# A change to a kernel

A Trainium2 kernel in raw Bass. Each change is traced through the code before it is run; then its result is given, and at the end why.

## The inputs

From the reference program:

~~~python
D_MODEL = 1024
BATCH = 1
SEQ = 256
DEPTH = 1
NORM_EPS = 1e-6
N_BRANCHES = 4
BRANCH_WIDTH = 512
D_FF = 4 * D_MODEL
Q_BLOCK = 128
DN_HEADS = 4
DN_HEAD_DIM = 128
DN_CONV = 4
DN_CHUNK = 64
MLA_HEADS = 4
MLA_Q_RANK = 256
MLA_KV_RANK = 128
MLA_NOPE = 128
MLA_ROPE = 64
MLA_V = 128
MLA_QK_DIM = MLA_NOPE + MLA_ROPE
ROPE_THETA = 10000.0
SG_GROUPS = 4
SG_GROUP_DIM = 128
SG_CHUNK = 128
FOX_HEADS = 4
FOX_HEAD_DIM = 128
IN_SPLITS = (
    3 * DN_HEADS * DN_HEAD_DIM,
    DN_HEADS * DN_HEAD_DIM,
    DN_HEADS,
    DN_HEADS,
    MLA_Q_RANK,
    MLA_KV_RANK,
    MLA_ROPE,
    SG_GROUPS * SG_GROUP_DIM,
    SG_GROUPS * SG_GROUP_DIM,
    3 * FOX_HEADS * FOX_HEAD_DIM,
    FOX_HEADS,
    N_BRANCHES * D_MODEL,
)
D_IN = sum(IN_SPLITS)
DEPTH_2 = 2
PLE_DIM = 256
N_EVEN = (DEPTH_2 + 1) // 2
N_ODD = DEPTH_2 // 2
SSD_HEADS = 16
SSD_HEAD_DIM = 64
SSD_INNER = SSD_HEADS * SSD_HEAD_DIM
SSD_GROUPS = 2
SSD_HPG = SSD_HEADS // SSD_GROUPS
SSD_STATE = 128
def setup_inputs(seed=0):
    out = dict(first_inputs(seed))
    for name, value in second_inputs(seed + 1).items():
        if name != "x":
            out[name + "_2"] = value
    return out
def setup_inputs(seed=0):
    import zlib
    import numpy as np
    out = dict(_drawn_inputs(seed))
    spreads = {}
    factors = {'mla_q_norm_g': 5.233,
     'mla_kv_norm_g': 3.37,
     'mla_qk_q_g': 5.053,
     'mla_qk_k_g': 5.242,
     'fox_q_norm_g': 4.035,
     'fox_k_norm_g': 4.323,
     'ssd_conv_b_2': 8.0,
     'ssd_d_2': 47.886,
     'ssd_norm_w_2': 200.0,
     'b_qkv_2': 8.0,
     'attn_sinks_2': 8.0,
     'b_o_2': 5.099,
     'b_ple_gate_2': 8.0,
     'dn_a_log': 32.6,
     'sg_v_norm_g': 3.476,
     'dn_dt_bias': 8.0,
     'dn_out_norm_g': 3.189}
    for name, (base, spread) in spreads.items():
        noise = np.random.default_rng([zlib.crc32(name.encode()), seed]).standard_normal(out[name].shape)
        drawn = base * np.exp(spread * noise) if base else spread * noise
        out[name] = jnp.asarray(drawn.astype(out[name].dtype))
    for name, factor in factors.items():
        out[name] = (out[name] * factor).astype(out[name].dtype)
    return out
~~~

## The kernel

This version passes the check below. Parts that the changes do not touch are left out, as marked.

~~~python
from contextlib import ExitStack
import numpy as np
import concourse.bass as bass
from concourse import mybir
F32 = mybir.dt.float32
F32R = mybir.dt.float32r
I32 = mybir.dt.int32
ACT = mybir.ActivationFunctionType
ALU = mybir.AluOpType
AX_X = mybir.AxisListType.X
P = 128
TOK = 256
NT = TOK // P
D = 1024
KD = D // P
# ... lines 16 to 19 left out
W = 512
# ... lines 21 to 23 left out
IN_SIZES = (3 * W, W, DN_H, DN_H, MLA_QR, MLA_KVR, ROPE, W, W, 3 * W, DN_H, 4 * D)
# ... lines 25 to 29 left out
DFF2 = ((8 * D + 3 * 256 - 1) // (3 * 256)) * 256
KF2 = DFF2 // P
PLE = 256
AH, AKV, AD = 16, 4, 64
M_XBC, M_DT, M_B = D, D + XBC, D + XBC + SSD_H
M_C, M_H = M_B + D, M_B + 2 * D
ALPHA = 4 ** 0.25
ZA, ZB = 336, 344
UK = 2
RAW = 5
# ... lines 40 to 47 stand in the diff
    if width == SSD_H + ZA:
        return (c0, SSD_H), (0, ZA)
    return ((c0, width),)
def gemm_plan():
    g = []
    for j, n in enumerate(("dq", "dk", "dv")):
        g.append((n, "w_in", KD, O_DN + j * W, W, "F"))
    g.append(("abc", "w_in", KD, O_A, ABC + DN_H, "T"))
    g.append(("z", "w_in", KD, O_Z, W, "T"))
    for j, n in enumerate(("fq", "fk", "fv")):
        g.append((n, "w_in", KD, O_FOX + j * W, W, "T"))
    g.append(("sv", "w_in", KD, O_SV, W, "T"))
    g.append(("su", "w_in", KD, O_SU, W, "F"))
    def gates(i):
        for c in range(2):
            g.append((f"gate{i}_{c}", "w_in", KD, O_GATE + i * D + c * W, W, "T"))
    def branch(i):
        for c in range(2):
            g.append((f"br{i}_{c}", f"w_branch{i}", 4, c * W, W, "T"))
    gates(0)
    branch(0)
    for j in range(2):
        g.append((f"uq{j}", "mla_w_uq", 2, j * 2 * QK, 2 * QK, "T"))
    for j in range(2):
        g.append((f"ukv{j}", "mla_w_ukv", 1, j * W, W, "T"))
# ... lines 73 to 75 left out
    for c in range(2):
        g.append((f"wo{c}", "w_out", KD, c * W, W, "T"))
    for c in range(DFF // W):
        g.append((f"f1_{c}", "w_ff1", KD, c * W, W, "F"))
    for c in range(2):
        g.append((f"f2_{c}", "w_ff2", DFF // P, c * W, W, "T"))
    for c in range(3):
        if c == 2:
            g.append(("dt", "w_in_mix", KD, M_DT, SSD_H + ZA, "T"))
        g.append((f"xbc{c}", "w_in_mix", KD, M_XBC + c * W, W, "F"))
    for c in range(2):
        g.append((f"mz{c}", "w_in_mix", KD, ZA + c * ZB, ZB, "T"))
    for c in range(2):
        for n, o in (("sc", M_C), ("sh", M_H), ("sb", M_B)):
            g.append((f"{n}{c}", "w_in_mix", KD, o + c * W, W, "F"))
    for part, k0 in (("a", KD), ("b", 0)):
        for c in range(2):
# ... lines 93 to 100 stand in the diff
                for c in range(2):
                    g.append((f"ao{c}{part}", "w_o", kt, c * W, W, "T", k0))
        for c in range(2):
            g.append((f"pw{i}_{c}", f"w_ple{i}", 2, c * W, W, "T"))
        for c in range(-(-DFF2 // W)):
            w = min(W, DFF2 - c * W)
            g.append((f"fg{i}_{c}", f"w_gate{i}", KD, c * W, w, "F"))
            g.append((f"fu{i}_{c}", f"w_up{i}", KD, c * W, w, "F"))
        for c in range(2):
            g.append((f"fd{i}_{c}", f"w_down{i}", KF2, c * W, W, "T"))
        for c in range(2):
            g.append((f"pg{i}_{c}", f"w_pgate{i}", KD, c * W, W, "T"))
    chunks, units, left = {}, [], [0, 0]
    for n, (name, w, kt, c0, width, mode, *k0) in enumerate(g):
        first, k0 = len(units), k0[0] if k0 else 0
        for k in range(0, kt, UK):
            units.append((w, k0 + k, min(UK, kt - k), c0, width))
        if name not in PARTIAL:
# ... lines 119 to 121 left out
TURNS = (("x1", KD), ("oa", 4), ("cqkv", 3), ("merged", KD), ("x2", KD), ("x3", KD), ("p0", 2), ("y", KD),
         ("x4", KD), ("x5", KD), ("x6", KD), ("p1", 2), ("x7", KD), ("x8", KD))
HALVES = 4
def turn_plan():
    plan, at = {}, 0
# ... lines 127 to 132 left out
def const_table():
    i = np.arange(P)
    same = (i[:, None] // 64) == (i[None, :] // 64)
    parts = {
# ... lines 137 to 140 left out
        "ident": np.eye(P),
# ... lines 142 to 156 left out
    at, cols = 0, []
# ... lines 158 to 161 left out
    return np.ascontiguousarray(np.concatenate(cols, axis=1))
# ... lines 163 to 170 left out
    out, at = {}, 0
# ... lines 172 to 175 left out
def build(nc, a, out):
    chunks, units = gemm_plan()
    turns = turn_plan()
# ... lines 179 to 183 left out
    with ctx:
# ... lines 185 to 191 left out
        X = sb("X", [P, NT, D])
        XThi = sb("XThi", [P, KD, TOK], F32R)
        XTlo = sb("XTlo", [P, KD, TOK], F32R)
# ... lines 195 to 201 left out
        rs = sb("rs", [P, 16])
# ... lines 203 to 213 left out
        ident = con("ident")
# ... lines 215 to 227 left out
        attn_sum2 = sb("attn_sum2", [P, 2, 4, 2])
# ... lines 229 to 292 left out
        PThi = sb("PThi", [P, 2, TOK], F32R)
        PTlo = sb("PTlo", [P, 2, TOK], F32R)
# ... lines 295 to 300 left out
        moments = sb("moments", [P, NT, 2])
# ... lines 302 to 307 left out
        lnr = sb("lnr", [P, 5, D])
        pin = sb("pin", [P, NT, PLE])
# ... lines 310 to 339 left out
        bo = sb("bo", [P, D], where=m5)
# ... lines 341 to 358 left out
        pm = ctx.enter_context(nc.psum_tensor("pm", [P, 4, BANK], F32))
# ... lines 360 to 367 left out
        S = {n: sem(n) for n in names}
# ... lines 369 to 378 left out
        def begun(name, n):
            return chunks[name][1] + n
# ... lines 381 to 412 left out
        def _(sp_):
            sp_.dma_start(X[:, 0, :], a["x"][0:P, :]).then_inc(S["x_in"], 16)
            sp_.dma_start(X[:, 1, :], a["x"][P:2 * P, :]).then_inc(S["x1_in"], 16)
# ... lines 416 to 427 left out
            sp_.dma_start(rows_out[:, :, 0:W], X[:, :, 0:W]).then_inc(S["out_done"], 16)
            for t in range(NT):
                sp_.wait_ge(S["x_end"], 4 + t)
                sp_.dma_start(rows_out[:, t, W:D], X[:, t, W:D]).then_inc(S["out_done"], 16)
            sp_.wait_ge(S["out_done"], 48)
        @block.gpsimd
        def _(pool):
            for u, (w, k, nk, c0, width) in enumerate(units):
                pool.wait_ge(S["w_hi"], u + 1)
                nc.gpsimd.tensor_tensor(wlo[:, u % SPLIT, 0:nk, 0:width], raw[:, u % RAW, 0:nk, 0:width],
                                        whi[:, u % SPLIT, 0:nk, 0:width].bitcast(F32),
                                        ALU.subtract).then_inc(S["w_lo"], 1)
        @block.scalar
        def _(act):
            seq = [0]
            def link(ins):
                seq[0] += 1
                ins.then_inc(S["act_seq"], 1)
                act.wait_ge(S["act_seq"], seq[0])
# ... lines 447 to 451 left out
            def high_halves(until):
                while split[0] < min(until, len(units)):
                    u = split[0]
                    w, k, nk, c0, width = units[u]
                    act.wait_ge(s_raw[u % RAW], 16 * arrived[u])
                    if u >= SPLIT:
                        act.wait_ge(S["w_used"], u - SPLIT + 1)
                    fn(whi[:, u % SPLIT, 0:nk, 0:width], raw[:, u % RAW, 0:nk, 0:width],
                       ACT.Copy).then_inc(S["w_hi"], 1)
                    split[0] += 1
            def ready(name):
                high_halves(landed(name) + AHEAD)
                act.wait_ge(S["w_used"], landed(name))
# ... lines 465 to 468 left out
            def turn(name, hi, gain=None, first=0, stop=None):
                g0, n, nf = turns[name]
                for g in range(first, n if stop is None else stop):
                    k = min(2, nf - 2 * g)
                    act.wait_ge(S["t_pe"], g0 + g + 1)
                    bank = pm[:, (g0 + g) % 4, 0:k * TOK].rearrange("p (f t) -> p f t", t=TOK)
                    if gain is None:
                        fn(hi[:, 2 * g:2 * g + k, :], bank, ACT.Copy).then_inc(S["t_hi"], 1)
                    else:
                        for f in range(k):
                            last = fn(hi[:, 2 * g + f, :], bank[:, f, :], ACT.Copy, scale=gain(2 * g + f))
                        last.then_inc(S["t_hi"], 1)
            def turn_tile(name, hi, t):
                g0 = turns[name][0]
                for h in range(2):
                    g = g0 + 2 * t + h
                    act.wait_ge(S["t_pe"], g + 1)
                    bank = pm[:, g % 4, :].rearrange("p (f t) -> p f t", t=P)
                    fn(hi[:, 4 * h:4 * h + 4, t * P:(t + 1) * P], bank, ACT.Copy).then_inc(S["t_hi"], 1)
# ... lines 488 to 502 left out
            rstd(rs[:, 0:NT], ss[:, 0:NT], D, eps6).then_inc(S["rstd"], 1)
            act.wait_ge(S["cols"], 1)
            fn(colA[:], pm[:, 0, 0:n_a], ACT.Copy)
            fn(colB[:], pm[:, 0, P:P + n_b], ACT.Copy).then_inc(S["cols"], 1)
            act.wait_ge(S["cols"], 2)
# ... lines 508 to 555 left out
            for s in range(6):
                for hf in range(2):
                    act.wait_ge(S["dn_t1"], 2 * s + hf + 1)
                    cols = slice(hf * TOK, (hf + 1) * TOK)
                    fn((d_t1 if s else d_x)[:, cols], pm[:, 2 * hf, 0:TOK], ACT.Copy).then_inc(S["dn_t1c"], 1)
# ... lines 561 to 563 left out
            fn(merged[:], fx[:, :, 0:D], ACT.Square).then_inc(S["f_sq"], 1)
# ... lines 565 to 600 left out
            rstd(rs[:, 0:8], ss[:, 0:8], DH, eps6).then_inc(S["dn_orn"], 1)
# ... lines 602 to 609 left out
            act.wait_ge(S["t_lo"], turns["oa"][0] + turns["oa"][1])
# ... lines 611 to 633 left out
            for i in range(2):
                act.wait_ge(S["m_ss"], i + 1)
                rstd(rs[:, 8 * i:8 * i + 8], ss[:, 8 * i:8 * i + 8], QK, eps6).then_inc(S["m_rn"], 1)
# ... lines 637 to 706 left out
            rstd(rs[:, 0:NT], ss[:, 0:NT], D, eps6).then_inc(S["rstd"], 1)
# ... lines 708 to 721 left out
            act.dma_start(pin[:], a["p0"].rearrange("(t p) d -> p t d", p=P)).then_inc(S["p_in"], 16)
# ... lines 723 to 729 left out
            turn("p0", PThi)
# ... lines 731 to 737 left out
            high_halves(begun("xbc2", 2) + AHEAD)
# ... lines 739 to 744 left out
            high_halves(begun("mz1", 1) + AHEAD)
# ... lines 746 to 749 left out
            high_halves(begun("mz1", 3) + AHEAD)
            act.wait_ge(S["s_st"], 1)
            fn(hst[:], pm[:, 2:4, :].rearrange("p a b -> p (a b)"), ACT.Copy).then_inc(S["s_stc"], 1)
            def squares(b):
                act.wait_ge(S["b_yd"], b + 1)
                t, cols = b // 2, slice((b % 2) * W, (b % 2 + 1) * W)
                return fn((xe, hst)[t][:, cols], yd[:, t, cols], ACT.Square, accum_out=ss[:, b:b + 1])
            for hb in range(8):
# ... lines 758 to 760 left out
                if hb == 1:
                    leave("mz1", zz[:, :, ZA + ZB:D], ACT.Silu)
                    logs()
                if hb in (1, 4, 7):
                    high_halves(begun("sc0", (1, 4, 7).index(hb)) + AHEAD)
# ... lines 766 to 769 left out
            rstd(rs[:, 0:4], ss[:, 0:4], W, eps5).then_inc(S["y_ss"], 1)
# ... lines 771 to 774 left out
                fn(BYhi[:, 8 + 4 * c:12 + 4 * c, :], accF(f"sb{c}"), ACT.Copy).then_inc(S["c_hi"], 1)
            high_halves(landed("mo1a") + AHEAD)
            turn("y", BYhi[:, 0:8, :], lambda f: bcol("ssd_norm_w", f))
            def load_rows(i):
                for j, n in enumerate(("ln_mix_g", "ln_mix_b", "ln_ffn_g", "ln_ffn_b", "b_ple_gate")):
# ... lines 780 to 785 stand in the diff
                rstd(rs[:, t:t + 1], moments[:, t, 1:2], 1, eps5).then_inc(S["ln_rs"], 1)
            def feed_forward(i):
                mixed = landed(("mo1b", "ao1c")[i])
                high_halves(mixed - (APART, 2)[i] + SPLIT)
                logs()
# ... lines 791 to 793 left out
                turn_tile(("x4", "x7")[i], XThi, 0)
                leave(f"pw{i}_0", pwt[:, 0])
                turn_tile(("x4", "x7")[i], XThi, 1)
                leave(f"pw{i}_1", pwt[:, 1])
                for c in range(-(-DFF2 // W)):
                    k = 6 * i + c
                    nf = chunks[f"fg{i}_{c}"][4] // P
                    if k:
                        act.wait_ge(S["h_x"], k)
                    leave(f"fg{i}_{c}", sg[:, 0:nf, :], ACT.Silu)
# ... lines 804 to 806 left out
                high_halves(landed(f"fd{i}_0") + AHEAD)
                down = landed(f"fd{i}_1")
                high_halves(down - APART + SPLIT)
# ... lines 810 to 812 left out
                turn_tile(("x5", "x8")[i], XThi, 0)
                layer_norm(2 * i + 1, 1)
                turn_tile(("x5", "x8")[i], XThi, 1)
                def sigmoid(part, view):
                    act.wait_ge(S["g_x"], 2 * i + part + 1)
                    fn(view, view, ACT.Sigmoid).then_inc(S["g_s"], 1)
                high_halves(landed(f"pg{i}_0") + AHEAD)
                sigmoid(0, accT(f"pg{i}_0"))
                if i == 0:
                    high_halves(landed("pg0_1") - 1 + AHEAD)
                    turn("x6", XThi, stop=2)
                    high_halves(landed("pg0_1") + AHEAD)
                    sigmoid(1, accT("pg0_1"))
                else:
                    for t in range(NT):
                        sigmoid(1 + t, accT("pg1_1")[:, t])
            feed_forward(0)
            logs()
# ... lines 831 to 838 stand in the diff
                for f in range(4):
                    last = fn(aqT[:, 4 * c + f, :], accF(f"aq{c}")[:, f, :], ACT.Identity,
# ... lines 841 to 846 stand in the diff
            last.then_inc(evac_at("ak")[0], 1)
            act.wait_ge(*evac_at("ak"))
            for kv in range(AKV):
# ... lines 850 to 856 stand in the diff
                act.wait_ge(S["a_s"], st + 5)
                for j in range(2):
                    sc = scores(st)[:, j]
                    fn(sc[:, 0:P], sc[:, 0:P], ACT.Exp, bias=neg[:, j, 0:1], accum_out=total[:, j, 0:1])
                    fn(sc[:, P:3 * P], sc[:, P:3 * P], ACT.Exp, bias=neg[:, j, 1:2], accum_out=total[:, j, 1:2])
# ... lines 862 to 883 left out
        def _(v):
            seq = [0]
            V = nc.vector
            def link(ins):
                seq[0] += 1
                ins.then_inc(S["dve_seq"], 1)
                v.wait_ge(S["dve_seq"], seq[0])
            def turn(name, hi, lo, gain=None, first=0, stop=None):
                g0, n, nf = turns[name]
                for g in range(first, n if stop is None else stop):
                    k = min(2, nf - 2 * g)
                    v.wait_ge(S["t_hi"], g0 + g + 1)
                    bank = pm[:, (g0 + g) % 4, 0:k * TOK].rearrange("p (f t) -> p f t", t=TOK)
                    if gain is None:
                        V.tensor_tensor(lo[:, 2 * g:2 * g + k, :], bank, hi[:, 2 * g:2 * g + k, :].bitcast(F32),
                                        ALU.subtract).then_inc(S["t_lo"], 1)
                    else:
                        for f in range(k):
                            last = V.scalar_tensor_tensor(
# ... lines 903 to 917 stand in the diff
                return V.tensor_scalar(out_, sums, 1.0 / n, eps, ALU.mult, ALU.add)
            def refine(out_, r, x, y):
                link(V.tensor_tensor(y, x, r, ALU.mult))
                link(V.scalar_tensor_tensor(out=y, in0=y, scalar=-0.5, in1=r, op0=ALU.mult, op1=ALU.mult))
                return V.scalar_tensor_tensor(out=out_, in0=y, scalar=1.5, in1=r, op0=ALU.add, op1=ALU.mult)
            def refine_columns(first, n):
                cols = [slice(c, c + 1) for c in range(first, first + n)]
                for c in cols:
                    last = V.tensor_scalar(rw[:, c], rv[:, c], rs[:, c], rs[:, c], ALU.mult, ALU.mult)
                link(last)
                for c in cols:
                    last = V.tensor_scalar(rw[:, c], rw[:, c], -0.5, 1.5, ALU.mult, ALU.add)
                link(last)
                for c in cols:
                    last = V.tensor_scalar(rs[:, c], rw[:, c], rs[:, c], None, ALU.mult)
                link(last)
            def softplus_tail(x, y, n, bank, first=64, step=64):
                at = [bank[:, first + step * i:first + step * i + NT * n].rearrange("p (t h) -> p t h", t=NT) for i in range(3)]
# ... lines 936 to 955 left out
            link(variance(rv[:, 0:NT], ss[:, 0:NT], D, 1e-6))
            refine_columns(0, NT)
            v.wait_ge(S["eye"], 1)
            for t in range(NT):
                last = V.tensor_scalar(scale[:, t, :], pm[:, 3, 0:P], rs[:, t:t + 1], None, ALU.mult)
            last.then_inc(S["xn"], 1)
            v.wait_ge(S["cols"], 2)
# ... lines 963 to 1035 left out
            V.tensor_tensor(gcs[:, 2:4, :], sums[:, 2:4, :], gcs[:, 0:2, :], ALU.subtract).then_inc(S["dn_gcs"], 1)
# ... lines 1037 to 1068 left out
            V.tensor_tensor(by_tile(d_y), con("identc").unsqueeze(1).to_broadcast([P, 8, 64]), by_tile(d_mls[0]),
                            ALU.subtract).then_inc(S["dn_y1"], 1)
# ... lines 1071 to 1074 left out
            for s in range(2, 6):
                for hf in range(2):
                    half = slice(hf * TOK, (hf + 1) * TOK)
# ... lines 1078 to 1089 left out
            for hf in range(2):
                half = slice(hf * TOK, (hf + 1) * TOK)
                v.wait_ge(S["dn_pq"], 8 + hf + 1)
                V.tensor_tensor(d_y[:, half], d_y[:, half], pm[:, 2 * hf, 0:TOK], ALU.subtract).then_inc(S["dn_y"], 1)
# ... lines 1094 to 1159 left out
            for g in range(4):
                half = pm[:, g // 2, (g % 2) * TOK:(g % 2 + 1) * TOK].rearrange("p (n t) -> p n t", n=NT)
# ... lines 1162 to 1176 left out
            V.tensor_tensor(BRlo[:, branch_tiles(2), :].rearrange("p a b -> p (a b)"), spatial,
                            BRhi[:, branch_tiles(2), :].rearrange("p a b -> p (a b)").bitcast(F32),
                            ALU.subtract).then_inc(S["s_lo"], 1)
# ... lines 1180 to 1231 left out
            def output_low1(st):
                v.wait_ge(S["a_hi"], st + 1)
                V.tensor_tensor(heads_tiles(BRlo, st), pm[:, 2 * (st % 2), :], heads_tiles(BRhi, st).bitcast(F32),
                                ALU.subtract).then_inc(S["a_lo"], 1)
# ... lines 1236 to 1268 left out
            for c in range(DFF // W):
# ... lines 1270 to 1278 left out
                V.tensor_tensor(FFlo[:, 4 * c:4 * c + 4, :], f1s[:], FFhi[:, 4 * c:4 * c + 4, :].bitcast(F32),
                                ALU.subtract).then_inc(S["f1_lo"], 1)
# ... lines 1281 to 1332 left out
            V.tensor_tensor(acs[:, 2, :], sums[:, 2, :], acs[:, 0, :], ALU.subtract).then_inc(S["s_acc"], 1)
# ... lines 1334 to 1357 left out
            def short_output(c):
# ... lines 1359 to 1362 left out
                V.tensor_tensor(BYlo[:, 8 + 4 * c:12 + 4 * c, :], accF(f"sb{c}"),
                                BYhi[:, 8 + 4 * c:12 + 4 * c, :].bitcast(F32), ALU.subtract)\
# ... lines 1365 to 1367 left out
            def decays(hb):
                c, first = hb // 4, 8 * (hb // 2 % 2) + 4 * (hb % 2)
                v.wait_ge(S["b_row"], hb + 1)
                for r in range(4):
                    row = pm[:, row_bank(hb), r * P:(r + 1) * P]
                    last = V.scalar_tensor_tensor(out=row, in0=row, scalar=acs[:, c, first + r:first + r + 1],
                                                  in1=con("strict"), op0=ALU.subtract, op1=ALU.mult)
# ... lines 1375 to 1404 left out
            for k in range(4):
                last = V.tensor_scalar(y4[:, k, :], y4[:, k, :], rs[:, k:k + 1], None, ALU.mult)
            last.then_inc(S["y_n"], 1)
            short_output(0)
            short_input(1)
            short_output(1)
            turn("y", BYhi[:, 0:8, :], BYlo[:, 0:8, :], lambda f: bcol("ssd_norm_w", f))
            def staged(turned, t, c):
# ... lines 1413 to 1442 stand in the diff
                        v.wait_ge(S["w_used"], landed(name))
                        residual(n, name, turned, 0, 0)
                        residual(n, name, turned, 0, 1).then_inc(evac_at(name)[0], 1)
                        v.wait_ge(*evac_at(name))
                        for t in range(NT):
                            V.bn_stats(stats[:, t, 0, :], staged(turned, t, 0))
                    else:
# ... lines 1450 to 1463 stand in the diff
                    k = 6 * i + c
                    nf = chunks[f"fg{i}_{c}"][4] // P
                    v.wait_ge(S["w_used"], landed(f"fu{i}_{c}"))
                    v.wait_ge(*evac_at(f"fg{i}_{c}"))
                    if k:
# ... lines 1469 to 1474 left out
                    V.tensor_tensor(Hlo[:, 4 * c:4 * c + nf, :], fh[:, 0:nf, :],
                                    Hhi[:, 4 * c:4 * c + nf, :].bitcast(F32), ALU.subtract).then_inc(S["h_lo"], 1)
                layer_norm(2 * i + 1, 2, (f"fd{i}_0", f"fd{i}_1"), ("x5", "x8")[i])
                def gate(part, c, t, whole=True):
                    cols = slice(c * W, (c + 1) * W)
                    name = f"pg{i}_{c}"
                    n = len(range(*t.indices(NT)))
                    gate = accT(name)[:, t]
                    V.tensor_tensor(gate, gate, lnr[:, 4, cols].unsqueeze(1).to_broadcast([P, n, W]), ALU.add)\
                        .then_inc(S["g_x"], 1)
                    v.wait_ge(S["g_s"], 2 * i + part + 1)
                    v.wait_ge(*evac_at(f"pw{i}_{c}"))
                    link(V.tensor_tensor(gate, gate, pwt[:, c, t], ALU.mult))
                    last = V.tensor_tensor(X[:, t, cols], gate, X[:, t, cols], ALU.add)
                    last.then_inc(S["x_end"], 1)
                    v.wait_ge(S["x_end"], 2 * i + part + 1)
                    if whole:
                        V.engine_nop().then_inc(evac_at(name)[0], 1)
                both = slice(0, NT)
                v.wait_ge(S["w_used"], landed(f"pg{i}_0"))
                gate(0, 0, both)
                if i == 0:
                    turn("x6", XThi, XTlo, stop=2)
                    v.wait_ge(S["w_used"], landed("pg0_1"))
                    gate(1, 1, both)
                else:
                    v.wait_ge(S["t_half"], 5)
                    gate(1, 1, slice(0, 1), False)
                    v.wait_ge(S["w_used"], landed("pg1_1"))
                    gate(2, 1, slice(1, 2))
            feed_forward(0)
            turn("x6", XThi, XTlo, first=2)
            turn("p1", PThi, PTlo)
            V.tensor_scalar(nsink[:], headv("attn_sinks"), -1.0, None, ALU.mult)
            v.wait_ge(*evac_at("ak"))
            wmask = span("causal1", "causal2").unsqueeze(1).to_broadcast([P, 2, 3 * P])
            def masked(st):
# ... lines 1512 to 1514 left out
                link(V.scalar_tensor_tensor(out=sc, in0=sc, scalar=AD ** -0.5, in1=wmask, op0=ALU.mult, op1=ALU.add))
# ... lines 1516 to 1519 left out
                V.tensor_tensor(score_side(st, 1), score_side(st, 1), sink, ALU.subtract).then_inc(S["a_s"], 1)
# ... lines 1521 to 1528 left out
            def output_low(st):
                v.wait_ge(S["a_hi"], st + 5)
                V.tensor_tensor(ATlo[:, st, :], pm[:, 2 * (st % 2), 0:TOK], AThi[:, st, :].bitcast(F32),
                                ALU.subtract).then_inc(S["a_lo"], 1)
# ... lines 1533 to 1536 left out
            v.wait_ge(S["q_in"], 32)
            V.tensor_tensor(av[:], accT("av"), bv[:].unsqueeze(1).to_broadcast([P, NT, AKV * AD]), ALU.add)\
                .then_inc(evac_at("av")[0], 1)
            for st in range(8):
                if st < 7:
                    weighted(st + 1)
# ... lines 1543 to 1548 stand in the diff
        def _(pe):
            T = nc.tensor
            def turn(name, src, first=0, stop=None):
                g0, n, nf = turns[name]
                for g in range(first, n if stop is None else stop):
                    if g0 + g >= 4:
                        pe.wait_ge(S["t_lo"], g0 + g - 3)
                    for f in range(min(2, nf - 2 * g)):
                        for t in range(NT):
                            k = 2 * g + f
# ... lines 1559 to 1572 stand in the diff
                n, _, _, _, _, _, left = chunks[name]
                before = left - 1 if name not in PARTIAL else left
                if before and name not in CONTINUED:
                    pe.wait_ge(evac[n % 2], before)
            def unit_T(name, u, hi, lo, t):
                n, first, _, kt, width, _, _ = chunks[name]
                s, tok = u % SPLIT, slice(t * P, (t + 1) * P)
                o = acc[:, n % 2, t, 0:width]
                for i in range(units[u][2]):
                    k = UK * (u - first) + i
                    wh, wl = whi[:, s, i, 0:width], wlo[:, s, i, 0:width]
                    T.matmul(o, hi[:, k, tok], wh, start=k == 0 and name not in CONTINUED, stop=False)
# ... lines 1585 to 1596 stand in the diff
                        if t == 1:
# ... lines 1598 to 1605 stand in the diff
                if start == 0:
                    enter(name)
                for u in range(first + start, end if stop is None else first + stop):
                    if ready is not None:
                        pe.wait_ge(*ready(u - first))
                    pe.wait_ge(S["w_lo"], u + 1)
                    s = u % SPLIT
                    for i in range(units[u][2]):
                        k = UK * (u - first) + i
                        wh, wl = whi[:, s, i, 0:width], wlo[:, s, i, 0:width]
                        done, opens = ends and k == kt - 1, begins and k == 0
                        if mode == "T":
                            for t in range(NT):
                                tok = slice(t * P, (t + 1) * P)
                                o = acc[:, n % 2, t, 0:width]
                                T.matmul(o, hi[:, k, tok], wh, start=opens, stop=False)
                                T.matmul(o, hi[:, k, tok], wl, start=False, stop=False)
                                last = T.matmul(o, lo[:, k, tok], wh, start=False, stop=done)
                        else:
                            for f in range(width // P):
                                o = acc[:, n % 2, f // 2, (f % 2) * TOK:(f % 2 + 1) * TOK]
                                fs = slice(f * P, (f + 1) * P)
                                T.matmul(o, wh[:, fs], hi[:, k, :], start=opens and f % 2 == 0, stop=False,
                                         skip_group_check=True)
                                T.matmul(o, wh[:, fs], lo[:, k, :], start=False, stop=False, skip_group_check=True)
                                last = T.matmul(o, wl[:, fs], hi[:, k, :], start=False, stop=done,
                                                skip_group_check=True)
                    last.then_inc(S["w_used"], 1)
# ... lines 1634 to 1638 left out
            T.transpose(pm[:, 3, 0:P], ident, ident).then_inc(S["eye"], 1)
            pe.wait_ge(S["r_in"], 32)
            T.transpose(pm[:, 0, 0:n_a], rowsA[0:n_a, :], ident[0:n_a, 0:n_a])
            T.transpose(pm[:, 0, P:P + n_b], rowsB[0:n_b, :], ident[0:n_b, 0:n_b]).then_inc(S["cols"], 1)
            pe.wait_ge(S["x1_in"], 16)
            pe.wait_ge(S["cols"], 2)
            pe.wait_ge(S["xn"], 1)
            for k in range(KD):
                for t in range(NT):
                    last = T.matmul(pm[:, k // 2, (k % 2) * TOK + t * P:(k % 2) * TOK + (t + 1) * P],
                                    X[:, t, k * P:(k + 1) * P], scale[:, t, :], start=True, stop=True)
                if k % 2:
                    last.then_inc(S["t_pe"], 1)
            product("dq", XThi, XTlo, ready=turned("x1"))
# ... lines 1653 to 1687 left out
            for h in range(4):
                for t in range(NT):
                    i = (h * NT + t) * P
                    for j in range(2):
                        at, cols = i // 2, slice(i + 64 * j, i + 64 * j + 64)
# ... lines 1693 to 1730 left out
            for i in range(8):
                at, cols = slice(64 * i, 64 * i + 64), slice(P * i, P * i + P)
# ... lines 1733 to 1772 left out
            def half(name, hi, lo, u, i):
# ... lines 1774 to 1841 left out
            pe.wait_ge(*turned("cqkv")(1))
# ... lines 1843 to 1940 left out
            pe.wait_ge(S["p_in"], 16)
# ... lines 1942 to 1945 left out
            pe.wait_ge(*turned("p0")(0))
# ... lines 1947 to 1988 left out
            def heads_out(hb):
                b, half = hb // 2, hb % 2
                pe.wait_ge(S["b_m"], hb + 1)
                if b and not half:
                    pe.wait_ge(S["b_yd"], b)
                for r in range(4):
                    at = (4 * half + r) * SSD_D
# ... lines 1996 to 2013 left out
            for c in range(2):
                product(f"mo{c}a", BYhi[:, KD:], BYlo[:, KD:], ready=lambda j: (S["c_lo"], j // 2 + 1))
            pe.wait_ge(S["y_n"], 1)
            turn("y", yd)
            product("mo0b", BYhi[:, 0:KD], BYlo[:, 0:KD], ready=turned("y"))
# ... lines 2019 to 2052 stand in the diff
                if st == 4:
                    pe.wait_ge(*evac_at("aq1"))
                kv = st // 2
                for j in range(2):
                    r = slice(64 * j, 64 * j + 64)
                    keys = akr[r, kv // 2, :] if kv % 2 == j else akd[r, kv, :]
# ... lines 2059 to 2061 left out
            def transposed(st):
                pe.wait_ge(S["a_p"], st + 5)
                for h in range(2):
                    for j in range(3):
                        last = T.transpose(scores(st)[:, h, j * P:(j + 1) * P],
                                           wS2[:, st % 2, h, j * P:(j + 1) * P], ident)
                last.then_inc(S["a_pt"], 1)
            def mixed(st):
                kv = st // 2
                pe.wait_ge(S["a_ptc"], st + 5)
                for j in range(2):
                    o = pm[64 * j:64 * j + 64, 2 * (st % 2), 0:TOK]
                    pt = wPT2[:, st % 2, j]
                    mm(o, av[:, 0, kv * AD:(kv + 1) * AD], pt[:, 0:2 * P], stop=False)
                    last = mm(o[:, P:TOK], av[:, 1, kv * AD:(kv + 1) * AD], pt[:, 2 * P:3 * P], start=False)
                last.then_inc(S["a_o"], 1)
            def query(k):
                half("aq1", XThi, XTlo, k // 2, k % 2)
            def out_tile(name, at, i):
                half(name, AThi[:, at:at + 2], ATlo[:, at:at + 2], 0, i)
            def between(st):
                if st == 0:
                    query(2)
                elif st == 1:
                    query(4)
                elif st == 2:
                    query(6)
                    query(7)
                elif st == 3:
                    out_tile("ao1a", 0, 0)
                elif st == 4:
                    out_tile("ao0b", 2, 0)
                elif st == 5:
                    out_tile("ao1b", 2, 0)
                else:
                    half("ao0c", AThi[:, 4:8], ATlo[:, 4:8], 0, st - 6)
# ... lines 2098 to 2104 left out
                    out_tile("ao0a", 0, 0)
                    out_tile("ao0a", 0, 1)
                elif st == 3:
                    out_tile("ao1a", 0, 1)
                elif st == 4:
                    out_tile("ao0b", 2, 1)
                elif st == 5:
                    out_tile("ao1b", 2, 1)
            product("av", XThi, XTlo, 0, 2)
            pe.wait_ge(*turned("p1")(0))
            pe.wait_ge(*evac_at("aq0"))
# ... lines 2116 to 2131 left out
            tiles_apart("ao1c", AThi[:, 4:8], ATlo[:, 4:8], True, apart=2)
# ... lines 2133 to 2173 left out
~~~

## The check

Each version is built for the chip and then run in the instruction-level simulator with its race detector on. The run must end, and the outputs must be finite and agree with the reference within bounds. A version can fail by a data race, a semaphore race, a deadlock, NaN or inf, wrong values, a read of memory that it has not written, or a refusal by the build. The simulator fills memory that was never written with NaN and refuses most reads of bytes that still belong to an earlier tile.

## Change 1, to the kernel above

~~~diff
--- before.py
+++ after.py
@@ -40,8 +40,8 @@
 SPLIT = 6
 APART = 4
 AHEAD = SPLIT - 1
-PARTIAL = ("mo0a", "mo1a", "ao0a", "ao1a", "ao0b", "ao1b")
-CONTINUED = ("mo0b", "mo1b", "ao0b", "ao1b", "ao0c", "ao1c")
+PARTIAL = ("aq0a", "aka", "mo0a", "mo1a", "ao0a", "ao1a", "ao0b", "ao1b")
+CONTINUED = ("aq0", "ak", "mo0b", "mo1b", "ao0b", "ao1b", "ao0c", "ao1c")
 def pieces(c0, width):
     if width == ABC + DN_H:
         return (c0, ABC), (O_FF, DN_H)
@@ -93,8 +93,9 @@
             g.append((f"mo{c}{part}", "w_out_mix", KD, c * W, W, "T", k0))
     for i in range(2):
         if i == 1:
-            g.append(("aq0", "w_qkv", KD, 0, W, "F"))
-            g.append(("ak", "w_qkv", KD, D, AKV * AD, "F"))
+            for part, k0 in (("a", 0), ("", 4)):
+                g.append((f"aq0{part}", "w_qkv", 4, 0, W, "F", k0))
+                g.append((f"ak{part}", "w_qkv", 4, D, AKV * AD, "F", k0))
             g.append(("av", "w_qkv", KD, D + AKV * AD, AKV * AD, "T"))
             g.append(("aq1", "w_qkv", KD, W, W, "F"))
             for part, k0, kt in (("a", 0, 2), ("b", 2, 2), ("c", 4, 4)):
@@ -780,6 +781,7 @@
                     act.dma_start(lnr[:, j, :], a[f"{n}{i}"].partition_broadcast(P)).then_inc(S["ln_in"], 16)
             act.wait_ge(S["t_lo"], turns["y"][0] + turns["y"][1])
             load_rows(0)
+            act.dma_start(pin[:], a["p1"].rearrange("(t p) d -> p t d", p=P)).then_inc(S["p_in"], 16)
             high_halves(landed("mo0b") + AHEAD)
             def layer_norm(n, t):
                 act.wait_ge(S["ln_sum"], 2 * n + t + 1)
@@ -831,8 +833,7 @@
             load_rows(1)
             act.dma_start(bv[:], a["b_v"].partition_broadcast(P)).then_inc(S["q_in"], 16)
             act.dma_start(bo[:], a["b_o"].partition_broadcast(P)).then_inc(S["q_in"], 16)
-            act.dma_start(pin[:], a["p1"].rearrange("(t p) d -> p t d", p=P)).then_inc(S["p_in"], 16)
-            high_halves(begun("aq0", 2) + AHEAD)
+            high_halves(begun("aka", 1) + AHEAD)
             turn("x6", XThi, first=2)
             def queries(c):
                 ready(f"aq{c}")
@@ -841,6 +842,7 @@
                               bias=bcol("b_qk", 4 * c + f))
                 last.then_inc(evac_at(f"aq{c}")[0], 1)
             queries(0)
+            turn("p1", PThi)
             ready("ak")
             for f in range(2):
                 last = fn(akr[:, f, :], accF("ak")[:, f, :], ACT.Identity, bias=bcol("b_qk", 8 + f))
@@ -850,7 +852,6 @@
                 here, there = 64 * (kv % 2), 64 * (1 - kv % 2)
                 last = fn(akd[there:there + 64, kv, :], akr[here:here + 64, kv // 2, :], ACT.Copy)
             last.then_inc(S["a_kd"], 1)
-            turn("p1", PThi)
             high_halves(landed("av") + AHEAD)
             def exponentials(st):
                 neg, total = attn_neg2[:, st % 2], attn_sum2[:, st % 2]
@@ -903,15 +904,13 @@
                                 out=lo[:, 2 * g + f, :], in0=bank[:, f, :], scalar=gain(2 * g + f),
                                 in1=hi[:, 2 * g + f, :].bitcast(F32), op0=ALU.mult, op1=ALU.subtract)
                         last.then_inc(S["t_lo"], 1)
-            def turn_tile(name, hi, lo, t):
-                g0 = turns[name][0]
-                for h in range(2):
-                    g = g0 + 2 * t + h
-                    v.wait_ge(S["t_hi"], g + 1)
-                    bank = pm[:, g % 4, :].rearrange("p (f t) -> p f t", t=P)
-                    part = slice(4 * h, 4 * h + 4), slice(t * P, (t + 1) * P)
-                    V.tensor_tensor(lo[:, part[0], part[1]], bank, hi[:, part[0], part[1]].bitcast(F32),
-                                    ALU.subtract).then_inc(S["t_lo"], 1)
+            def turn_half(name, hi, lo, t, h):
+                g = turns[name][0] + 2 * t + h
+                v.wait_ge(S["t_hi"], g + 1)
+                bank = pm[:, g % 4, :].rearrange("p (f t) -> p f t", t=P)
+                part = slice(4 * h, 4 * h + 4), slice(t * P, (t + 1) * P)
+                V.tensor_tensor(lo[:, part[0], part[1]], bank, hi[:, part[0], part[1]].bitcast(F32),
+                                ALU.subtract).then_inc(S["t_lo"], 1)
             def scratch(bank, n, at=0):
                 return pm[:, bank, at:at + n]
             def variance(out_, sums, n, eps):
@@ -1413,30 +1412,28 @@
                 return pm[:, (turns[turned][0] + 2 * t + c) % 4, :]
             def residual(n, name, turned, c, t):
                 x = staged(turned, t, c)
-                last = V.scalar_tensor_tensor(out=x, in0=X[:, t, c * W:(c + 1) * W], scalar=ALPHA,
+                last = V.scalar_tensor_tensor(out=x, in0=X[:, t, c * W:(c + 1) * W], scalar=1.0 if n == 2 else ALPHA,
                                               in1=accT(name)[:, t], op0=ALU.mult, op1=ALU.add)
-                if n == 2:
-                    link(last)
-                    last = V.tensor_tensor(x, x, bo[:, c * W:(c + 1) * W], ALU.add)
                 return last
             def summed(n, turned, t):
                 link(V.bn_stats(stats[:, t, 1, :], staged(turned, t, 1)))
                 V.bn_aggr(moments[:, t, :], stats[:, t].rearrange("p c s -> p (c s)")).then_inc(S["ln_sum"], 1)
-            def normed(n, at, turned, t):
+            def centred(n, at, turned, t, c):
+                x = staged(turned, t, c)
+                return V.scalar_tensor_tensor(out=x, in0=x, scalar=moments[:, t, 0:1],
+                                              in1=lnr[:, at, c * W:(c + 1) * W], op0=ALU.subtract, op1=ALU.mult)
+            def scaled(at, turned, t, c):
+                cols = slice(c * W, (c + 1) * W)
+                V.scalar_tensor_tensor(out=X[:, t, cols], in0=staged(turned, t, c), scalar=rs[:, t:t + 1],
+                                       in1=lnr[:, at + 1, cols], op0=ALU.mult, op1=ALU.add).then_inc(S["xh"], 1)
+            def first_half(n, at, turned, t):
                 v.wait_ge(S["ln_sum"], 2 * n + t + 1)
                 link(variance(rv[:, t:t + 1], moments[:, t, 1:2], 1, 1e-5))
                 v.wait_ge(S["ln_in"], 16 * 5 * (n // 2 + 1))
-                for c in range(2):
-                    x = staged(turned, t, c)
-                    last = V.scalar_tensor_tensor(out=x, in0=x, scalar=moments[:, t, 0:1],
-                                                  in1=lnr[:, at, c * W:(c + 1) * W], op0=ALU.subtract, op1=ALU.mult)
-                link(last)
+                link(centred(n, at, turned, t, 0))
                 v.wait_ge(S["ln_rs"], 2 * n + t + 1)
                 refine_columns(t, 1)
-                for c in range(2):
-                    cols = slice(c * W, (c + 1) * W)
-                    V.scalar_tensor_tensor(out=X[:, t, cols], in0=staged(turned, t, c), scalar=rs[:, t:t + 1],
-                                           in1=lnr[:, at + 1, cols], op0=ALU.mult, op1=ALU.add).then_inc(S["xh"], 1)
+                scaled(at, turned, t, 0)
             def layer_norm(n, at, products, turned):
                 for c, name in enumerate(products):
                     if c == 0:
@@ -1450,14 +1447,30 @@
                         v.wait_ge(S["t_half"], n + 1)
                         link(residual(n, name, turned, 1, 0))
                         summed(n, turned, 0)
-                        normed(n, at, turned, 0)
+                        first_half(n, at, turned, 0)
+                        link(centred(n, at, turned, 0, 1))
+                        scaled(at, turned, 0, 1)
                         v.wait_ge(S["w_used"], landed(name))
                         residual(n, name, turned, 1, 1).then_inc(evac_at(name)[0], 1)
                         v.wait_ge(*evac_at(name))
-                        summed(n, turned, 1)
-                        turn_tile(turned, XThi, XTlo, 0)
-                        normed(n, at, turned, 1)
-                        turn_tile(turned, XThi, XTlo, 1)
+                        if n % 2:
+                            turn_half(turned, XThi, XTlo, 0, 0)
+                            turn_half(turned, XThi, XTlo, 0, 1)
+                            summed(n, turned, 1)
+                            first_half(n, at, turned, 1)
+                            link(centred(n, at, turned, 1, 1))
+                            turn_half(turned, XThi, XTlo, 1, 0)
+                            scaled(at, turned, 1, 1)
+                            turn_half(turned, XThi, XTlo, 1, 1)
+                        else:
+                            summed(n, turned, 1)
+                            first_half(n, at, turned, 1)
+                            turn_half(turned, XThi, XTlo, 0, 0)
+                            link(centred(n, at, turned, 1, 1))
+                            scaled(at, turned, 1, 1)
+                            turn_half(turned, XThi, XTlo, 1, 0)
+                            turn_half(turned, XThi, XTlo, 0, 1)
+                            turn_half(turned, XThi, XTlo, 1, 1)
             layer_norm(0, 0, ("mo0b", "mo1b"), "x4")
             def feed_forward(i):
                 for c in range(-(-DFF2 // W)):
@@ -1543,6 +1556,10 @@
                 output_low(st)
                 if st < 6:
                     masked(st + 2)
+                if 1 < st < 6:
+                    t, cols = (st - 2) // 2, slice(st % 2 * W, (st % 2 + 1) * W)
+                    V.scalar_tensor_tensor(out=X[:, t, cols], in0=X[:, t, cols], scalar=ALPHA, in1=bo[:, cols],
+                                           op0=ALU.mult, op1=ALU.add)
             layer_norm(2, 0, ("ao0c", "ao1c"), "x7")
             feed_forward(1)
         @block.tensor
@@ -1559,14 +1576,16 @@
                             last = T.transpose(pm[:, (g0 + g) % 4, f * TOK + t * P:f * TOK + (t + 1) * P],
                                                src[:, t, k * P:(k + 1) * P], ident)
                     last.then_inc(S["t_pe"], 1)
+            def turn_half(name, n, t, h):
+                g = turns[name][0] + 2 * t + h
+                pe.wait_ge(S["xh"], 4 * n + 2 * t + h + 1)
+                for f in range(4):
+                    k = 4 * h + f
+                    last = T.transpose(pm[:, g % 4, f * P:(f + 1) * P], X[:, t, k * P:(k + 1) * P], ident)
+                last.then_inc(S["t_pe"], 1)
             def turn_tile(name, n, t):
-                for h in range(2):
-                    g = turns[name][0] + 2 * t + h
-                    pe.wait_ge(S["xh"], 4 * n + 2 * t + h + 1)
-                    for f in range(4):
-                        k = 4 * h + f
-                        last = T.transpose(pm[:, g % 4, f * P:(f + 1) * P], X[:, t, k * P:(k + 1) * P], ident)
-                    last.then_inc(S["t_pe"], 1)
+                turn_half(name, n, t, 0)
+                turn_half(name, n, t, 1)
             def turned(name):
                 return lambda j: (S["t_lo"], turns[name][0] + j + 1)
             def enter(name):
@@ -1585,12 +1604,16 @@
                     T.matmul(o, hi[:, k, tok], wl, start=False, stop=False)
                     last = T.matmul(o, lo[:, k, tok], wh, start=False, stop=k == kt - 1 and name not in PARTIAL)
                 return last
-            def tiles_apart(name, hi, lo, half, between=None, apart=APART):
+            def tiles_apart(name, hi, lo, half, between={}, apart=APART, ready=None):
                 n, first, end, kt, width, mode, left = chunks[name]
                 if end - first == apart:
                     enter(name)
                 for t in range(NT):
                     for u in range(end - apart, end):
+                        if (t, u - end + apart) in between:
+                            between[t, u - end + apart]()
+                        if ready is not None:
+                            pe.wait_ge(*ready(t, u - first))
                         if t == 0:
                             pe.wait_ge(S["w_lo"], u + 1)
                         last = unit_T(name, u, hi, lo, t)
@@ -1598,8 +1621,6 @@
                             last.then_inc(S["w_used"], 1)
                     if t == 0 and half:
                         last.then_inc(S["t_half"], 1)
-                    if t == 0 and between is not None:
-                        between()
             def product(name, hi, lo, start=0, stop=None, ready=None):
                 n, first, end, kt, width, mode, left = chunks[name]
                 begins, ends = name not in CONTINUED, name not in PARTIAL
@@ -2019,34 +2040,35 @@
             tiles_apart("mo1b", BYhi[:, 0:KD], BYlo[:, 0:KD], True)
             def feed_forward(i):
                 a_turn, b_turn = (("x4", "x5"), ("x7", "x8"))[i]
-                for c in range(2):
-                    product(f"pw{i}_{c}", PThi, PTlo, ready=lambda j: turned(("p0", "p1")[i])(0))
-                    turn_tile(a_turn, 2 * i, c)
+                def p_turned(t, j):
+                    return turned(("p0", "p1")[i])(0)
+                tiles_apart(f"pw{i}_0", PThi, PTlo, False, {(1, 0): lambda: turn_tile(a_turn, 2 * i, 0)}, 1, p_turned)
+                tiles_apart(f"pw{i}_1", PThi, PTlo, False, {(1, 0): lambda: turn_half(a_turn, 2 * i, 1, 0)}, 1, p_turned)
+                turn_half(a_turn, 2 * i, 1, 1)
                 n = -(-DFF2 // W)
                 for c in range(n):
-                    product(f"fg{i}_{c}", XThi, XTlo, ready=None if c else lambda j: turned(a_turn)(HALVES - 1))
+                    product(f"fg{i}_{c}", XThi, XTlo, ready=None if c else lambda j: turned(a_turn)(1 + 2 * (j // 2)))
                     product(f"fu{i}_{c}", XThi, XTlo)
                 product(f"fd{i}_0", Hhi, Hlo, ready=lambda j: (S["h_lo"], n * i + j // 2 + 1))
                 product(f"fd{i}_1", Hhi, Hlo, 0, KF2 // UK - APART)
                 tiles_apart(f"fd{i}_1", Hhi, Hlo, True)
                 turn_tile(b_turn, 2 * i + 1, 0)
-                pe.wait_ge(*turned(b_turn)(1))
-                def second():
-                    turn_tile(b_turn, 2 * i + 1, 1)
-                    pe.wait_ge(*turned(b_turn)(3))
-                tiles_apart(f"pg{i}_0", XThi, XTlo, False, second)
+                tiles_apart(f"pg{i}_0", XThi, XTlo, False, {(0, 3): lambda: turn_half(b_turn, 2 * i + 1, 1, 0), (1, 1): lambda: turn_half(b_turn, 2 * i + 1, 1, 1)},
+                            ready=lambda t, j: turned(b_turn)(2 * t + j // 2))
             feed_forward(0)
             product("pg0_1", XThi, XTlo, 0, 3)
             pe.wait_ge(S["x_end"], 1)
             turn("x6", X, stop=2)
             product("pg0_1", XThi, XTlo, 3)
-            product("aq0", XThi, XTlo, 0, 2, ready=turned("x6"))
+            product("aq0a", XThi[:, 0:4], XTlo[:, 0:4], ready=turned("x6"))
+            product("aka", XThi[:, 0:4], XTlo[:, 0:4], 0, 1)
             pe.wait_ge(S["x_end"], 2)
             turn("x6", X, first=2)
-            product("aq0", XThi, XTlo, 2, ready=turned("x6"))
-            product("ak", XThi, XTlo)
+            product("aka", XThi[:, 0:4], XTlo[:, 0:4], 1)
+            product("aq0", XThi[:, 4:8], XTlo[:, 4:8], ready=lambda j: turned("x6")(2 + j))
             pe.wait_ge(S["p_in"], 32)
             turn("p1", pin)
+            product("ak", XThi[:, 4:8], XTlo[:, 4:8])
             def score(st):
                 if st >= 2:
                     pe.wait_ge(S["a_lo"], st + 3)
~~~

### Trace

1. The diff, hunk by hunk.
- `PARTIAL`/`CONTINUED` gain aq0a, aka, aq0, ak; this affects the `acc` slots, `start`/`stop` flags and evacuation counts.
- `gemm_plan`: aq0 and ak are each split into two chunks of kt 4, ordered aq0a, aka, aq0, ak.
- ScalarE: the p1 load into `pin` moves earlier (`p_in`). `high_halves(begun("aka", 1) + AHEAD)` replaces the aq0 form. `turn("p1", PThi)` moves ahead of `ready("ak")`.
- VectorE: `turn_half`, `centred`, `scaled`, `first_half` appear. The order of `t_lo` increments changes for even n. `bo` moves out of `residual` into the attention loop, writing `X`.
- TensorE: `turn_half`; `tiles_apart` with a `between` dict and `ready`; pw through `tiles_apart`; new waits for fg and pg; a new aq0/ak schedule.

2. Accumulator slots. Two chunks are added before av, so the parity n % 2 of av and all later chunks is kept. aq0a and aq0 share one slot, aka and ak the other. `opens = begins and k == 0` is true only in aq0a and aka; `done = ends and k == kt - 1` only in aq0 and ak. In "F" mode `start=opens and f % 2 == 0` clears the bank at f=0, and f=1 then overwrites under clear bits, matching the Trainium skill's PSUM page (`first_mm` clears the bank's bits, and a later flagless matmul overwrites where clear). aka in between uses the other slot, so it cannot clear aq0's bits. The `chunks` assignment is left out, but `before = left - 1 if name not in PARTIAL else left` already handles the mo and ao pairs.

3. Operands of the halves. aq0 units carry k0=4, i.e. weight rows 4..7, and use `XThi[:, 4:8]`. aq0a waits `turned("x6")` j=0,1, covering k 0..3. aq0 waits 2+j, covering k 4..7. aka follows aq0a and ak follows aq0, so neither reads an unturned tile.

4. Does the new order starve the weight splitter? Let E be the end of pg0_1: aq0a is E, E+1; aka E+2, E+3; aq0 E+4, E+5; ak E+6, E+7. `high_halves(landed("pg0_1") + AHEAD)` splits through E+4, enough for aka's first unit. `begun("aka", 1) + AHEAD` is E+8; its last unit E+7 needs `w_used` at least E+2, i.e. aq0a finished, which precedes `turn("x6", X, first=2)` on TensorE. `ready("aq0")` goes through E+10 and needs E+5; aq0's first unit E+4 is already split. `ready("ak")` goes through E+12 and needs E+7; unit E+6 is split. No cycle.
`enter("aka")` waits for pg0_1's evacuation, made by VectorE in `gate(1, 1, both)`. That gate needs pg0_1's landing, pw0_1's evacuation and the sigmoid, none of which follows aka.

5. p1. Could the early DMA overwrite `pin` while p0 is being transposed? ScalarE's `turn("p0", PThi)` waited `t_pe` for that transpose, and the DMA is issued later on the same queue. The wait for `p_in` 16 precedes the transpose, so the second increment cannot meet it. TensorE runs `turn("p1", pin)` after aq0; ScalarE takes it after `queries(0)`; VectorE takes it before waiting on ak's evacuation. TensorE's p1 bank wait, for group g−4, is x6 group 0's `t_lo`, already reached. `PThi` is overwritten after pw0_1 has landed.

6. Even n, the reordered `t_lo`. VectorE posts g0 (t0,h0), g0+2 (t1,h0), g0+1 (t0,h1), g0+3 (t1,h1). The fg wait is `1 + 2 * (j // 2)`: j=0,1 needs g0+2 posts, which are both tokens' h=0, k 0..3. j=2,3 needs g0+4 posts, all of them. That count fits the actual order. fu follows fg. Later bank waits of `turn("x6")` come after all four posts of x4 and x5.

7. Liveness for x4. TensorE: pw0_0 t=0; then `turn_tile` t=0, waiting `xh` 1 and 2, posted by VectorE before it waits on mo1b; then pw0_0 t=1. pw0_1 enters after mo1b's evacuation, posted before `summed(n, turned, 1)`. `turn_half` (1,0) waits `xh` 3 from `first_half` t=1, which needs only ScalarE's `ln_rs`. VectorE's `turn_half` (0,0) waits `t_hi` for g0, fed by `turn_tile(..., XThi, 0)`. `xh` 4 follows; then (1,0) waits `t_hi` g0+3, fed after `leave("pw0_0")`, whose product needs nothing more. The lines 791-793 that hold layer_norm calls are left out; nothing visible makes ScalarE wait for the new VectorE order. Units for both pw are split: `mixed - APART + SPLIT` is mixed+2; for i=1 mixed+4.

8. Odd n, x5 and x8. `t_lo` posts in g order. pg waits `2 * t + j // 2`: t=0 j=0,1 for g0; j=2,3 for g0+1; t=1 for g0+2 then g0+3. `turn_half` (1,0) is issued before unit 3 of t=0, and (1,1) before unit 1 of t=1. VectorE's `turn_half(turned, XThi, XTlo, 1, 0)` precedes `scaled(at, turned, 1, 1)`: it needs `t_hi` g0+3 from ScalarE, which needs `t_pe` from the (0,3) insertion. That insertion waits only `xh` (1,0), already posted in `first_half`. So `xh` (1,1) comes, and (1,1) proceeds. The former code demanded all four t=0 units before turning tile 1, so demand for split weights before that turn is now smaller.

9. PSUM and X hazards. Each half has its own bank (g % 4). TensorE overwrites a staged bank only after that half's `xh`, which follows the last staged read. While VectorE works on g3, TensorE writes g2; ScalarE reads g2 only after `t_pe`, and VectorE subtracts after `t_hi`. No engine pair meets in a bank. ScalarE writes tile 1 columns of `XThi` while pg0_0 reads tile 0 columns: disjoint. `centred` is linked before its `scaled` in every branch, with `rs` linked inside `refine_columns`.

10. Bias folding. st=2,3,4,5 gives (t,c) = (0,0),(0,1),(1,0),(1,1): each quarter exactly once. `bo` arrived by `v.wait_ge(S["q_in"], 32)` before the loop. TensorE's x6 reads of `X` ended before VectorE passed `t_hi`. Could residual n=2 read a stale `X`, since the new writes have no semaphore and the Trainium skill's VectorE page says the DRAIN does not make same-engine read-after-write safe? The residual first waits `w_used` for ao0c, which consumes `ATlo` of st 6 and 7 through `a_lo`, posted by later VectorE instructions than the st=5 write. The queue is FIFO and many instructions intervene, with waits. ALPHA*X + bo + product, scaled 1.0, equals the old sum.

11. `pw` through `unit_T`: kt=2, one unit, `start` at k=0 and `stop` at k=1 for each t, `w_used` once at t=1, no `t_half` post since `half` is False. The waits for `t_half` 5 keep their count.

12. Weighing. The riskiest new access is fg's early read under a counter whose posts are out of g order; `turned(a_turn)(1 + 2 * (j // 2))` closes it. Second is the unsemaphored `X` update, closed by the `w_used` wait on ao0c. Remaining doubt sits in omitted lines, such as the late callers of `tiles_apart`. The forecast is a pass.

Verdict before the run: it passes the check (chance of passing: 85 in 100).

### Result

The version passed the check. It also gave the right result on a Trainium2 chip.

## Why change 1 passed

A near version failed with a data race:

~~~text
RaceCondition: Single-core race (core 0)
READ(attn_sum2) without proper synchronization with prior op WRITE(attn_sum2) which is DVE instruction #697, but this READ is only synchronized with DVE instructions through #696.
Prior Instruction I-4820 : DVE TensorTensor wait:S[a_e]>=12 out=[dt.float32@attn_sum2_set+8:[[16, 128], [1, 4]]] in=[dt.float32@pm_set+1416:[[2048, 128], [1, 4]], dt.float32@attn_sum2_set+8:[[16, 128], [1, 4]]] op=AluOpType.add  update:S[dve_seq]++1
Current Instruction I-4822 : DVE Reciprocal wait:S[dve_seq]>=197 out=[dt.float32@attn_inv2_set+8:[[16, 128], [1, 4]]] in=[dt.float32@attn_sum2_set+8:[[16, 128], [1, 4]]]  update:S[dve_seq]++1
~~~

From that version to this one:

~~~diff
--- before.py
+++ after.py
@@ -1559,7 +1559,6 @@
                 if 1 < st < 6:
                     t, cols = (st - 2) // 2, slice(st % 2 * W, (st % 2 + 1) * W)
-                    last = V.scalar_tensor_tensor(out=X[:, t, cols], in0=X[:, t, cols], scalar=ALPHA, in1=bo[:, cols],
-                                                  op0=ALU.mult, op1=ALU.add)
-            link(last)
+                    V.scalar_tensor_tensor(out=X[:, t, cols], in0=X[:, t, cols], scalar=ALPHA, in1=bo[:, cols],
+                                           op0=ALU.mult, op1=ALU.add)
             layer_norm(2, 0, ("ao0c", "ao1c"), "x7")
             feed_forward(1)
~~~

The tightest place is the new `X` update in the attention loop, a VectorE write with no semaphore. At `st` 5 it is the last VectorE instruction of the trip. `output_low(6)` and `output_low(7)` follow on the same queue and post `a_lo`. `ao0c` takes `AThi[:, 4:8]`, and `layer_norm(2, ...)` waits for its `w_used` before `residual` reads `X`. `output_low` raises `a_lo`; the TensorE line that waits for it before ao0c stands among left-out ones.

The near version tried to guard the write with `link(last)` after the loop. `link` does `seq[0] += 1` when called, but `ins.then_inc(S["dve_seq"], 1)` hangs the increment on the `st` 5 instruction, already ahead of `weighted(7)`. From there `dve_seq` ran one ahead of `seq`. The message shows this: Reciprocal waits `S[dve_seq]>=197`, yet that covers DVE only through #696, while the add writing `attn_sum2` is #697. The add's `S[a_e]>=12` fits `st` 7 (likely; `weighted` is not printed).

The deciding rule comes from the code: `link` is right only while no later instruction on the engine has been linked. The VectorE skill page says a same-engine read-after-write needs more than the DRAIN, so the count matters. The passing version leaves the write unlinked, so 197 again means the add.

The trace in hindsight. The forecast was right. Step 10 decided it: it asked whether the `X` write without a semaphore could be read stale, and closed it with the `w_used` wait on ao0c. It did not consider what linking that write late would do, which the near version shows. Step 8 closes the early pg0_0 units with "demand for split weights before that turn is now smaller". The printed `high_halves(down - APART + SPLIT)` reaches only two pg units, and three now precede the (0,3) turn, so left-out ScalarE lines must split the third. The former order, which passed with those lines, needed all four by then, so the step holds. Steps 2, 5, 7 and 10 also lean on left-out lines. The pass settles the slot counts and weight order in the simulator; the chip run gave the right result.

To carry over. When an instruction is given a counted increment after later counted instructions have been issued on the same engine, recount every wait in between: the increment fires at the instruction's place, not where the helper is called.
